# Two-layer conditioned transformer trunk with four gated attention branches

A Trainium2 kernel in Tile, and a series of changes to it. Each change is traced through the code, then its result is given.

The kernel runs two layers over 256 tokens of width 2048: a conditioned norm, four attention branches, a sigmoid-gated merge and a gated output projection with residual. Dense weights stream through `wr` tiles on the sync queue in program order, are split into `wh` and `wl` float32r parts, and `mm3` accumulates three products per block in PSUM. Attention is a generator in `side`; each `advance` call inside `dense` or `rest` traces one more step of it between the dense products. `turn` and `turned` transpose by 32×32 blocks on VectorE and a pass through a DRAM scratch tensor. Semaphores and slot waits come from the framework, which gives each tag its `bufs` slots in first-write order and releases a slot after the last access to its tile.

## The inputs

The reference program's inputs, by name, type and shape:

~~~text
x: float32 [1, 256, 2048]
c: float32 [1, 2048]
norm_g: float32 [2, 2048]
w_ada: float32 [2, 2048, 6144]
b_ada: float32 [2, 6144]
w_in: float32 [2, 2048, 7168]
a_sink: float32 [2, 4]
c_q_norm: float32 [2, 128]
c_k_norm: float32 [2, 128]
d_rel_bias: float32 [2, 4, 15, 31]
w_gate_merge: float32 [2, 2048, 8192]
w_branch: float32 [2, 4, 512, 2048]
w_out: float32 [2, 2048, 2048]
final_g: float32 [2048]
~~~

## The kernel

This version passes the check below.

~~~python
import math
from contextlib import ExitStack
import numpy as np
import concourse.bass as bass
import concourse.tile as tile
from concourse import mybir
from concourse._compat import with_exitstack
F32 = mybir.dt.float32
F32R = mybir.dt.float32r
AF = mybir.ActivationFunctionType
ALU = mybir.AluOpType
AX = mybir.AxisListType
P = 128
DM = 2048
SEQ = 256
DEPTH = 2
HD = 128
NT = SEQ // P
KT = DM // P
CH = 512
NCH = DM // CH
EPS = 1e-6
NEG = -1e30
SCALE = HD ** -0.5
GRID_W = 64
NA_ROWS, NA_COLS = 8, 16
ADA_GROUPS = ((2, 3, 3, 4, 4), (4, 4, 4, 4))
START_ORDER = (0, 1, 2, 9, 8, 7, 6, 5, 4, 3, 13, 12, 11, 10)
BRANCHES = ((4, 2, 0), (4, 4, 3), (4, 2, 7), (4, 4, 10))
@with_exitstack
def trunk_kernel(ctx: ExitStack, tc: tile.TileContext, a, out):
    nc = tc.nc
    def pool(name, bufs, **kw):
        return ctx.enter_context(tc.tile_pool(name=name, bufs=bufs, **kw))
    PSUM = bass.MemoryType.PSUM
    const = pool("const", 1)
    wraw = pool("wraw", 3)
    wsp = pool("wsp", 3)
    big = pool("big", 1)
    adap = pool("adap", 2)
    qkp = pool("qkp", 2)
    one = pool("one", 1)
    two = pool("two", 2)
    sm = pool("sm", 4)
    ps_acc = pool("ps_acc", 4, space=PSUM)
    ps_s = pool("ps_s", 1, space=PSUM)
    ps_t = pool("ps_t", 2, space=PSUM)
    def load_const(name, shape, src):
        t = const.tile(shape, F32, name=name)
        nc.scalar.dma_start(t, src)
        return t
    ident = load_const("ident", [P, P], a["ident"])
    ones = const.tile([P, P], F32, name="ones")
    nc.gpsimd.memset(ones, 1.0)
    ccol = load_const("ccol", [P, KT], a["c"])
    csil = const.tile([P, KT], F32, name="csil")
    nc.scalar.activation(csil, ccol, AF.Silu)
    cb = const.tile([P, DM], F32, name="cb")
    crow = one.tile([1, DM], F32, name="gate")
    nc.sync.dma_start(crow, a["c_row"])
    for q in range(NCH):
        ps = ps_t.tile([P, 4, P], F32, name="T").rearrange("p a b -> p (a b)")
        nc.tensor.matmul(ps, ones[0:1, :], crow[:, q * CH:(q + 1) * CH], start=True, stop=True)
        nc.scalar.activation(cb[:, q * CH:(q + 1) * CH], ps, AF.Silu)
    def late_consts():
        return (load_const("rope1", [P, 2, NT, HD // 2], a["rope1"]),
                load_const("mask_a", [P, SEQ + P], a["mask_a"]), load_const("mask_b", [P, SEQ + P], a["mask_b"]))
    rope1 = mask_a = mask_b = None
    xscr = nc.dram_tensor("x_scratch", [NT, P, DM], F32, kind="Internal").ap()
    hold = []
    def load_w(src):
        raw = wraw.tile([P, 4, CH], F32, name="wr")
        tc.keep_in_program_order(nc.sync.dma_start(raw, src))
        if hold:
            hold[1] -= 1
            if hold[1] < 1:
                hold.clear()
        parts = []
        for h in range(2):
            hi = wsp.tile([P, 2, CH], F32R, name="wh", bufs=4)
            lo = wsp.tile([P, 2, CH], F32R, name="wl", bufs=4)
            r = raw[:, 2 * h:2 * h + 2, :]
            nc.scalar.copy(hi, r)
            if hold and (h or hold[1] < 2):
                with tc.issue_after(hold[0]):
                    nc.vector.tensor_sub(lo, r, hi.bitcast(F32))
            else:
                nc.vector.tensor_sub(lo, r, hi.bitcast(F32))
            parts += [(hi[:, 0, :], lo[:, 0, :]), (hi[:, 1, :], lo[:, 1, :])]
        return parts
    def split_to(dst_h, dst_l, src):
        nc.scalar.copy(dst_h, src)
        return nc.vector.tensor_sub(dst_l, src, dst_h.bitcast(F32))
    def mm3(ps, xh, xl, w, start, stop):
        wh, wl = w
        nc.tensor.matmul(ps, xh, wh, start=start, stop=False)
        nc.tensor.matmul(ps, xh, wl, start=False, stop=False)
        nc.tensor.matmul(ps, xl, wh, start=False, stop=stop)
    side = []
    def advance():
        while side:
            try:
                next(side[0])
                return
            except StopIteration:
                side.pop(0)
    def finish(done):
        while not done():
            advance()
    def dense(actT, srcs, skew=False):
        ps = [ps_acc.tile([P, CH], F32, name="acc") for _ in range(NT)]
        n = 4 * len(srcs)
        body = srcs[:2] if skew else srcs
        for kg, src in enumerate(body):
            w = load_w(src)
            background()
            for j in range(4):
                k = 4 * kg + j
                for t in range(NT):
                    mm3(ps[t], actT[t][0][:, k, :], actT[t][1][:, k, :], w[j], k == 0, k == n - 1)
            advance()
        if skew:
            w = load_w(srcs[2]) + load_w(srcs[3])
            for t in range(NT):
                for k in range(8, n):
                    mm3(ps[t], actT[t][0][:, k, :], actT[t][1][:, k, :], w[k - 8], False, k == n - 1)
        return ps
    def rsqrt(dst, src, n, mul):
        v = sm.tile([P, 8], F32, name="rs_v")[:, :n]
        nc.vector.tensor_scalar(v, src, mul, EPS, op0=ALU.mult, op1=ALU.add)
        s = sm.tile([P, 8], F32, name="rs_s")[:, :n]
        nc.scalar.activation(s, v, AF.Sqrt)
        y = sm.tile([P, 8], F32, name="rs_y")[:, :n]
        nc.vector.reciprocal(y, s)
        t = sm.tile([P, 8], F32, name="rs_t")[:, :n]
        nc.vector.tensor_mul(t, y, y)
        nc.vector.tensor_mul(t, t, v)
        nc.vector.tensor_scalar(t, t, -0.5, 1.5, op0=ALU.mult, op1=ALU.add)
        nc.vector.tensor_mul(dst, y, t)
    pending = []
    credit = [0.0, 0.0]
    def background():
        credit[0] += credit[1]
        while credit[0] >= 1.0:
            credit[0] -= 1.0
            if pending:
                pending.pop(0)()
    def ada_load(src, early=False):
        if early:
            raw = two.tile([P, 2048], F32, name="yT")
        else:
            raw = wraw.tile([P, 4, CH], F32, name="wr").rearrange("p a b -> p (a b)")
        tc.keep_in_program_order(nc.sync.dma_start(raw, src))
        return raw
    def ada_norm(l, early):
        shift = one.tile([P, KT], F32, name="shift", bufs=2)
        gs = one.tile([P, KT], F32, name="gs", bufs=2)
        bcol = one.tile([P, 2, KT], F32, name="bcol", bufs=2)
        nc.scalar.dma_start(bcol, a["b_cols"][l])
        g = one.tile([P, KT], F32, name="gcol", bufs=2)
        nc.scalar.dma_start(g, a["g_cols"][l])
        groups = []
        c0 = 0
        for m in ADA_GROUPS[l]:
            steps = []
            for i in range(2 * m):
                def step(i=i, m=m, c0=c0):
                    raw = ada_load(a["w_ada_n"][l, 2 * c0 + i], early and i % 2 == 0)
                    k = c0 + i // 2
                    nc.vector.scalar_tensor_tensor(raw, raw, 1.0, cb, op0=ALU.mult, op1=ALU.mult,
                                                   accum_out=(shift if i % 2 else gs)[:, k:k + 1])
                    if i == 2 * m - 1:
                        c = slice(c0, c0 + m)
                        nc.vector.tensor_add(gs[:, c], gs[:, c], bcol[:, 1, c])
                        nc.vector.scalar_tensor_tensor(gs[:, c], gs[:, c], 1.0, g[:, c], op0=ALU.add, op1=ALU.mult)
                        nc.vector.tensor_add(shift[:, c], shift[:, c], bcol[:, 0, c])
                steps.append(step)
            groups.append((c0, m, steps))
            c0 += m
        return gs, shift, groups
    def ada_gate(l):
        box = {}
        steps = []
        for q in range(NCH):
            for kb in range(4):
                def step(q=q, kb=kb):
                    if kb == 0:
                        if q:
                            total(q - 1)
                        else:
                            box["gate"] = one.tile([P, DM], F32, name="gate")
                            nc.scalar.dma_start(box["gate"], a["b_gate"][l:l + 1, :].to_broadcast([P, DM]))
                        acc = box["acc"] = adap.tile([P, CH], F32, name="ada_acc")
                    acc = box["acc"]
                    raw = ada_load(a["w_ada_g"][l, kb, q].rearrange("p a b -> p (a b)"), False)
                    for j in range(4):
                        k = 4 * kb + j
                        r = raw[:, j * CH:(j + 1) * CH]
                        if k == 0:
                            nc.vector.tensor_scalar(acc, r, csil[:, 0:1], None, op0=ALU.mult)
                        else:
                            nc.vector.scalar_tensor_tensor(acc, r, csil[:, k:k + 1], acc, op0=ALU.mult, op1=ALU.add)
                steps.append(step)
        def total(q):
            ps = ps_t.tile([P, 4, P], F32, name="T").rearrange("p a b -> p (a b)")
            nc.tensor.matmul(ps, ones, box["acc"], start=True, stop=True)
            g = box["gate"][:, q * CH:(q + 1) * CH]
            nc.vector.tensor_add(g, ps, g)
            if q == NCH - 1:
                box["done"] = True
        steps.append(lambda: total(NCH - 1))
        return box, steps
    def act_tiles():
        return [(big.tile([P, KT, P], F32R, name=f"aT_h{t}"), big.tile([P, KT, P], F32R, name=f"aT_l{t}"))
                for t in range(NT)]
    def normed(hT, x, rstd, gs, shift, c0, m, act):
        for t in range(NT):
            xn = two.tile([P, CH], F32, name="xn", tag="t2k", bufs=4)[:, :m * P]
            src = x[t][:, c0 * P:(c0 + m) * P]
            if act:
                nc.scalar.activation(xn, src, AF.Copy, scale=rstd[t])
            else:
                nc.vector.tensor_scalar(xn, src, rstd[t], None, op0=ALU.mult)
            ps = ps_t.tile([P, 4, P], F32, name="T")
            for j in range(m):
                nc.tensor.transpose(ps[:, j, :], xn[:, j * P:(j + 1) * P], ident)
            hf = two.tile([P, 4, P], F32, name="hf", tag="t2k", bufs=4)
            for j in range(m):
                k = c0 + j
                if act or j % 2:
                    nc.scalar.activation(hf[:, j, :], ps[:, j, :], AF.Identity, scale=gs[:, k:k + 1],
                                         bias=shift[:, k:k + 1])
                else:
                    nc.vector.tensor_scalar(hf[:, j, :], ps[:, j, :], gs[:, k:k + 1], shift[:, k:k + 1],
                                            op0=ALU.mult, op1=ALU.add)
            ins = split_to(hT[t][0][:, c0:c0 + m, :], hT[t][1][:, c0:c0 + m, :], hf[:, :m, :]).ins
            if not act and c0 == 0 and t == 0:
                hold[:] = [ins, 3]
    def rope(dst, src, t, nh):
        cos, sin = (rope1[:, i, t, None, :].to_broadcast([P, nh, HD // 2]) for i in range(2))
        t1 = two.tile([P, 4, HD], F32, name="rp1", tag="t2k", bufs=4)[:, :nh, :]
        t2 = two.tile([P, 4, HD], F32, name="rp2", tag="t2k", bufs=4)[:, :nh, :]
        lo, hi = slice(0, HD // 2), slice(HD // 2, HD)
        for d in (lo, hi):
            nc.vector.tensor_mul(t1[:, :, d], src[:, :, d], cos)
        nc.vector.tensor_mul(t2[:, :, lo], src[:, :, hi], sin)
        nc.vector.tensor_mul(t2[:, :, hi], src[:, :, lo], sin)
        nc.vector.tensor_sub(dst[:, :, lo], t1[:, :, lo], t2[:, :, lo])
        nc.vector.tensor_add(dst[:, :, hi], t1[:, :, hi], t2[:, :, hi])
    def axial_rope(dst, src, t, nh, tab):
        cos, sin = tab[:, 0, t, :], tab[:, 1, t, :]
        t1 = two.tile([P, 4, HD], F32, name="rp1", tag="t2k", bufs=4)[:, :nh, :]
        t2 = two.tile([P, 4, HD], F32, name="rp2", tag="t2k", bufs=4)[:, :nh, :]
        nc.vector.tensor_mul(t1, src, cos[:, None, :].to_broadcast([P, nh, HD]))
        e = HD // 4
        for b in range(2):
            for s in range(2):
                o = b * 2 * e
                d = slice(o + s * e, o + (s + 1) * e)
                f = slice(o + (1 - s) * e, o + (2 - s) * e)
                nc.vector.tensor_mul(t2[:, :, d], src[:, :, f], sin[:, None, d].to_broadcast([P, nh, e]))
        nc.vector.tensor_add(dst, t1, t2)
    turns = [0]
    def turn(srcs):
        ms = [math.prod(src.shape[1:]) // P for src in srcs]
        n = sum(ms)
        tw = two.tile([P, 4, 8, 32], F32, name="tw")
        tw = tw.rearrange("p j b r -> p (j b r)")[:, :4 * n * 32].rearrange("p (j b r) -> p j b r", j=4, b=n)
        b = 0
        for m, src in zip(ms, srcs):
            nc.vector.transpose(tw[:, :, b:b + m, :].rearrange("p j b r -> p b j r"), src)
            b += m
        turns[0] += 1
        sc = nc.dram_tensor(f"turn_{turns[0]}", [P, 4 * n * 32], F32, kind="Internal").ap()
        nc.gpsimd.dma_start(sc, tw.rearrange("p j b r -> p (j b r)"))
        return sc.rearrange("(i c) (j b r) -> j c i (b r)", i=4, j=4, r=32)
    def turned(dst, back, b0=0):
        m = dst.shape[2]
        for j in range(4):
            nc.gpsimd.dma_start(dst[32 * j:32 * j + 32].rearrange("p i b r -> p i (b r)"),
                                back[j][:, :, 32 * b0:32 * (b0 + m)])
    def head_norm(src, nh):
        ss = sm.tile([P, 8], F32, name="hn_ss")[:, :nh]
        junk = two.tile([P, CH], F32, name="hn_j", tag="t2k", bufs=4)[:, :HD]
        for h in range(nh):
            nc.scalar.activation(junk, src[:, h, :], AF.Square, accum_out=ss[:, h:h + 1])
        r = sm.tile([P, 8], F32, name="hn_r")[:, :nh]
        rsqrt(r, ss, nh, 1.0 / HD)
        return r
    def heads_state(nkv):
        return {
            "qT": qkp.tile([P, 4, SEQ], F32, name="qT"),
            "kT": qkp.tile([P, 4, NT * nkv, 32], F32, name=f"kT{nkv}", bufs=1),
            "v": qkp.tile([P, NT, nkv * HD], F32, name=f"v{nkv}", bufs=1),
            "sg": qkp.tile([P, NT, 4 * HD], F32, name="sg"),
        }
    def put_gate(st, src):
        for t in range(NT):
            nc.scalar.activation(st["sg"][:, t, :], src[t], AF.Silu)
        st["gate"] = turn([st["sg"][:, :, h * HD:(h + 1) * HD] for h in range(4)])
    def put_v(st, src):
        for t in range(NT):
            w = src[t].shape[-1]
            nc.scalar.copy(st["v"][:, t, :w], src[t])
    def put_qk(n, dstT, src, nh, ctab, gi):
        rots = []
        for t in range(NT):
            s = src[t].rearrange("p (h d) -> p h d", d=HD)
            if n == 3:
                rots.append(s)
                continue
            rot = two.tile([P, 4, HD], F32, name="rot", tag="t2k", bufs=4)[:, :nh, :]
            if n == 2:
                r = head_norm(s, nh)
                axial_rope(rot, s, t, nh, ctab[gi])
                nc.vector.tensor_mul(rot, rot, r[:, :, None].to_broadcast([P, nh, HD]))
            else:
                rope(rot, s, t, nh)
            rots.append(rot)
        back = turn(rots)
        if gi:
            turned(dstT, back)
        else:
            raw = two.tile([P, 4, 8, 32], F32, name="pT")
            turned(raw, back)
            for t in range(NT):
                nc.scalar.copy(dstT[:, :, t * P:(t + 1) * P].rearrange("p h (i r) -> p h i r", i=4),
                               raw[:, :, 4 * t:4 * t + 4, :].rearrange("p i h r -> p h i r"))
    def inproj(l, n, hT, ctab, given=None):
        nh, nkv, c0 = BRANCHES[n]
        st = given.pop("st", None) if given else None
        if st is None:
            st = heads_state(nkv)
        def chunk(c):
            if given and c in given:
                return given[c]
            return dense(hT, [a["w_in"][l - 1, kg, c0 + c] for kg in range(4)])
        put_gate(st, chunk(2 if nkv == 2 else 3))
        if nkv == 4:
            src = chunk(2)
            if src is not None:
                put_v(st, src)
        src = chunk(1)
        if nkv == 2:
            put_v(st, [s[:, 2 * HD:] for s in src])
        put_qk(n, st["kT"], [s[:, :nkv * HD] for s in src], nkv, ctab, 1)
        put_qk(n, st["qT"], chunk(0), nh, ctab, 0)
        return st
    def start(x, stats, ada, hT):
        gs, shift, groups = ada
        sa, sb = heads_state(2), heads_state(4)
        S = ps_s.tile([P, 2, NT, SEQ], F32, name="S").rearrange("p a t k -> p a (t k)")
        res = [[S[:, t, :] for t in range(NT)], [ps_acc.tile([P, CH], F32, name="acc") for _ in range(NT)]]
        pc = [one.tile([P, 2, NT, CH], F32, name=nm) for nm in ("gate", "dbias")]
        flat = lambda x: x.rearrange("p a b -> p (a b)").rearrange("p (a b) -> p a b", a=NT)
        flatk = lambda x: flat(x.rearrange("p i b r -> p i (b r)"))
        part = {2: sa["sg"], 6: sb["sg"], 5: sb["v"], 4: flatk(sb["kT"]), 3: flat(sb["qT"]),
                10: pc[0][:, 0], 11: pc[0][:, 1], 12: pc[1][:, 0], 13: pc[1][:, 1]}
        late = {}
        units = [0, [], []]
        anchor = [None]
        def weight():
            i = units[0]
            if i % 4 == 0 and i:
                units[1] = load_w(a["w_start"][i // 4])
            units[0] += 1
            return units[1][i % 4]
        def chunk(c, k0, m):
            w = [weight() for _ in range(m)]
            if c < 2:
                for j in range(m):
                    for t in range(NT):
                        mm3(res[c][t], hT[t][0][:, k0 + j, :], hT[t][1][:, k0 + j, :], w[j],
                            k0 + j == 0, k0 + j == KT - 1)
                return
            if c in (7, 8, 9) and not late:
                pq = two.tile([P, 2, NT, CH], F32, name="yT")
                late.update({9: pq[:, 0], 8: pq[:, 1], 7: two.tile([P, NT, CH], F32, name="pr")})
                part.update(late)
            for t in range(NT):
                ps = ps_acc.tile([P, CH], F32, name="acc")
                for j in range(m):
                    mm3(ps, hT[t][0][:, k0 + j, :], hT[t][1][:, k0 + j, :], w[j], j == 0, j == m - 1)
                dst = part[c][:, t, :]
                if k0 == 0:
                    anchor[0] = nc.scalar.copy(dst, ps).ins
                else:
                    nc.vector.tensor_add(dst, ps, dst)
        for s in groups[0][2]:
            s()
        units[1] = load_w(a["w_start"][0])
        rstd = [inv_rms(ss, inv_rms_head(ss)) for ss in stats]
        for g, (k0, m, _) in enumerate(groups):
            normed(hT, x, rstd, gs, shift, k0, m, True)
            if g + 1 == len(groups):
                break
            steps = list(groups[g + 1][2])
            n, done = len(steps), 0
            for i, c in enumerate(START_ORDER):
                while done < min(n, -(-(i + 1) * n // 12)):
                    steps[done]()
                    done += 1
                chunk(c, k0, m)
        for c in START_ORDER[:3]:
            chunk(c, k0, m)
        def rest(then):
            for c in START_ORDER[3:]:
                chunk(c, k0, m)
                advance()
                if c == 7:
                    then()
        tiles = lambda x: [x[:, t, :] for t in range(NT)]
        A = {"st": sa, 0: res[0], 1: res[1], 2: tiles(part[2])}
        B = {"st": sb, 0: tiles(part[3]), 1: tiles(part[4]), 2: None, 3: tiles(part[6])}
        C = {i: tiles(part[7 + i]) for i in range(3)}
        D = {i: tiles(part[10 + i]) for i in range(4)}
        return A, B, C, D, rest, anchor[0]
    def attention(n, st, dbias, sink, out):
        nkv = BRANCHES[n][1]
        heads = [[(2 * hp + j, 2 * hp + j if nkv == 4 else hp) for j in range(2)] for hp in range(2)]
        pTs = []
        yield
        yield
        for hp in range(2):
            S = ps_s.tile([P, 2, NT, SEQ], F32, name="S")
            for j, (h, kv) in enumerate(heads[hp]):
                for t in range(NT):
                    nc.tensor.matmul(S[:, j, t, :].rearrange("p (s i r) -> p s i r", s=NT, i=4),
                                     st["qT"][:, h, t * P:(t + 1) * P],
                                     st["kT"].rearrange("p i (s k) r -> p s k i r", s=NT)[:, :, kv],
                                     start=True, stop=True)
            mx = sm.tile([P, 2, NT], F32, name="mx")
            nm = sm.tile([P, 2, NT], F32, name="nm")
            pr = two.tile([P, 2, NT, SEQ], F32, name="pr")
            if n == 2:
                nc.vector.tensor_reduce(mx, S, axis=AX.X, op=ALU.max)
                nc.vector.tensor_scalar(nm, mx, -SCALE, None, op0=ALU.mult)
                src, sc = S, SCALE
            else:
                if n == 3:
                    nc.vector.scalar_tensor_tensor(pr.rearrange("p h t k -> p (h t k)"),
                                                   S.rearrange("p h t k -> p (h t k)"), SCALE,
                                                   dbias[:, 2 * hp:2 * hp + 2].rearrange("p h t k -> p (h t k)"),
                                                   op0=ALU.mult, op1=ALU.add)
                else:
                    m = mask_a if n == 0 else mask_b
                    for t in range(NT):
                        bias = m[:, None, (1 - t) * P:(1 - t) * P + SEQ].to_broadcast([P, 2, SEQ])
                        nc.vector.scalar_tensor_tensor(pr[:, :, t, :], S[:, :, t, :], SCALE, bias,
                                                       op0=ALU.mult, op1=ALU.add)
                nc.vector.tensor_reduce(mx, pr, axis=AX.X, op=ALU.max)
                if n == 0:
                    sk = sink[:, 2 * hp:2 * hp + 2, None].to_broadcast([P, 2, NT])
                    nc.vector.tensor_max(mx, mx, sk)
                nc.vector.tensor_scalar(nm, mx, -1.0, None, op0=ALU.mult)
                src, sc = pr, 1.0
            den = sm.tile([P, 2, NT], F32, name="den")
            for j in range(2):
                for t in range(NT):
                    nc.scalar.activation(pr[:, j, t, :], src[:, j, t, :], AF.Exp, bias=nm[:, j, t:t + 1], scale=sc,
                                         accum_out=den[:, j, t:t + 1])
            if n == 0:
                es = sm.tile([P, 2, NT], F32, name="es")
                nc.vector.tensor_add(es, sk, nm)
                nc.scalar.activation(es, es, AF.Exp)
                nc.vector.tensor_add(den, den, es)
            rd = sm.tile([P, 2, NT], F32, name="rd")
            nc.vector.reciprocal(rd, den)
            for j in range(2):
                for t in range(NT):
                    nc.vector.tensor_scalar(pr[:, j, t, :], pr[:, j, t, :], rd[:, j, t:t + 1], None, op0=ALU.mult)
            pT = two.tile([P, 4, 8, 32], F32, name="pT")
            turned(pT, turn([pr.rearrange("p j t k -> p (j t k)")]))
            pTs.append(pT)
            yield
        yt = two.tile([P, NT, 2, 4, P], F32R, name="yT")
        yield
        for hp in range(2):
            g = two.tile([P, 4, 4, 32], F32, name="gT", bufs=1)
            turned(g, st["gate"], 4 * hp)
            O = ps_t.tile([P, 4, P], F32, name="T")
            for j, (h, kv) in enumerate(heads[hp]):
                p = pTs[hp].rearrange("p i (b s) r -> p s b i r", s=NT)
                for kt in range(NT):
                    nc.tensor.matmul(O[:, 2 * j:2 * j + 2, :].rearrange("p t (i r) -> p t i r", i=4),
                                     st["v"][:, kt, kv * HD:(kv + 1) * HD], p[:, kt, 2 * j:2 * j + 2],
                                     start=kt == 0, stop=kt == NT - 1)
            y = g.rearrange("p i b r -> p b i r")
            nc.vector.tensor_mul(y, O.rearrange("p b (i r) -> p b i r", i=4), y)
            for t in range(NT):
                hi, lo = (yt[:, t, i, 2 * hp:2 * hp + 2, :].rearrange("p h (i r) -> p h i r", i=4) for i in range(2))
                split_to(hi, lo, g.rearrange("p i (h t) r -> p t h i r", t=NT)[:, t])
            yield
        out[n] = [(yt[:, t, 0], yt[:, t, 1]) for t in range(NT)]
    def merge(l, n, hT, yT, M):
        for q in range(NCH):
            g = dense(hT, [a["w_gate_merge"][l, kg, 4 * n + q] for kg in range(4)])
            sig = []
            for t in range(NT):
                s = M[t][:, q * CH:(q + 1) * CH] if n == 0 else two.tile([P, CH], F32, name="sig", tag="t2k", bufs=4)
                nc.scalar.activation(s, g[t], AF.Sigmoid)
                sig.append(s)
            pj = dense(yT, [a["w_branch"][l, n, q]])
            for t in range(NT):
                m = M[t][:, q * CH:(q + 1) * CH]
                if n == 0:
                    nc.vector.tensor_mul(m, pj[t], m)
                else:
                    tmp = two.tile([P, CH], F32, name="mtmp", tag="t2k", bufs=4)
                    nc.vector.tensor_mul(tmp, pj[t], sig[t])
                    nc.vector.tensor_add(m, m, tmp)
    def c_tables(l):
        tabs = []
        ropea = two.tile([P, 2, NT, HD], F32, name="ropea", tag="t2k", bufs=4)
        nc.scalar.dma_start(ropea, a["ropea"])
        gains = two.tile([P, 2, HD], F32, name="gains", tag="t2k", bufs=4)
        for gi, name in enumerate(("c_q_norm", "c_k_norm")):
            g = gains[:, gi, :]
            nc.scalar.dma_start(g, a[name][l:l + 1, :].to_broadcast([P, HD]))
            tab = one.tile([P, 2, NT, HD], F32, name=f"ctab{gi}")
            nc.gpsimd.tensor_mul(tab[:, 0], ropea[:, 0], g[:, None, :].to_broadcast([P, NT, HD]))
            for b in range(2):
                for s in range(2):
                    d = slice(64 * b + 32 * s, 64 * b + 32 * s + 32)
                    f = slice(64 * b + 32 * (1 - s), 64 * b + 32 * (1 - s) + 32)
                    nc.gpsimd.tensor_mul(tab[:, 1, :, d], ropea[:, 1, :, d],
                                         g[:, None, f].to_broadcast([P, NT, 32]))
            tabs.append(tab)
        return tabs
    x, rstd = [], []
    for t in range(NT):
        xt = big.tile([P, DM], F32, name=f"xm{t}")
        nc.sync.dma_start(xt, a["x"][t * P:(t + 1) * P, :])
        x.append(xt)
    def square(ss, xc, q):
        junk = two.tile([P, CH], F32, name="pr")
        nc.scalar.activation(junk, xc, AF.Square, accum_out=ss[:, q:q + 1])
    def inv_rms_head(ss):
        tot = sm.tile([P, 1], F32, name="sst")
        nc.vector.tensor_reduce(tot, ss[:, :NCH - 1], axis=AX.X, op=ALU.add)
        nc.vector.tensor_scalar(tot, tot, 1.0 / DM, EPS, op0=ALU.mult, op1=ALU.add)
        return tot
    def inv_rms(ss, head):
        ir = sm.tile([P, 8], F32, name="ir")
        s, v, y, t, r = (ir[:, i:i + 1] for i in range(5))
        nc.scalar.activation(s, ss[:, NCH - 1:NCH], AF.Sqrt, scale=1.0 / DM, bias=head)
        nc.vector.scalar_tensor_tensor(v, ss[:, NCH - 1:NCH], 1.0 / DM, head, op0=ALU.mult, op1=ALU.add)
        nc.vector.reciprocal(y, s)
        nc.vector.scalar_tensor_tensor(t, y, y, v, op0=ALU.mult, op1=ALU.mult)
        nc.vector.tensor_scalar(t, t, -0.5, 1.5, op0=ALU.mult, op1=ALU.add)
        nc.vector.tensor_mul(r, y, t)
        return r
    def layer_consts(l):
        sink = one.tile([P, 4], F32, name="sink", bufs=2)
        nc.scalar.dma_start(sink, a["a_sink"][l:l + 1, :].to_broadcast([P, 4]))
        return c_tables(l), sink
    def load_bias(l):
        dbias = one.tile([P, 4, NT, SEQ], F32, name="dbias")
        nc.scalar.dma_start(dbias, a["d_bias"][l])
        return dbias
    stats = []
    for t in range(NT):
        ss = sm.tile([P, 8], F32, name="ss")
        for q in range(NCH):
            square(ss, x[t][:, q * CH:(q + 1) * CH], q)
        stats.append(ss)
    ada = ada_norm(0, True)
    for l in range(DEPTH):
        hT = act_tiles()
        if l == 0:
            A, B, C, D, rest, anchor = start(x, stats, ada, hT)
            with tc.issue_after(anchor):
                rope1, mask_a, mask_b = late_consts()
                ctab, sink = layer_consts(l)
                nxt = ada_norm(1, False)
            norm_steps = [s for g in nxt[2] for s in g[2]]
            gate_box, steps = ada_gate(l)
            pending.extend(norm_steps[:24] + steps + norm_steps[24:])
            credit[1] = 0.56
        else:
            gs, shift, groups = ada
            for c0, m, _ in groups:
                normed(hT, x, rstd, gs, shift, c0, m, False)
            ctab, sink = layer_consts(l)
            gate_box, steps = ada_gate(l)
            pending.extend(steps)
            credit[:] = [-1.0, 0.2]
            A = B = C = D = None
        yT = {}
        def attend(n, st, dbias=None):
            side.append(attention(n, st, dbias, sink, yT))
        def merged(n):
            finish(lambda: n in yT)
            merge(l, n, hT, yT.pop(n), M)
        attend(0, inproj(l, 0, hT, ctab, A))
        if l == 0:
            stc = []
            rest(lambda: stc.append(inproj(l, 2, hT, ctab, C)))
            finish(lambda: 0 in yT)
        attend(1, inproj(l, 1, hT, ctab, B))
        M = [big.tile([P, DM], F32, name=f"xm{t}") for t in range(NT)]
        merged(0)
        attend(2, stc[0] if l == 0 else inproj(l, 2, hT, ctab))
        finish(lambda: 1 in yT)
        if l == 0:
            st = inproj(l, 3, hT, ctab, D)
            dbias = load_bias(l)
            attend(3, st, dbias)
            merged(1)
        else:
            merged(1)
            dbias = load_bias(l)
            attend(3, inproj(l, 3, hT, ctab), dbias)
        merged(2)
        merged(3)
        while "done" not in gate_box:
            pending.pop(0)()
        gate = gate_box["gate"]
        if l == 0:
            ada = nxt
        mT = act_tiles()
        for q in range(NCH):
            for t in range(NT):
                ps = ps_t.tile([P, 4, P], F32, name="T")
                for j in range(4):
                    o = (4 * q + j) * P
                    nc.tensor.transpose(ps[:, j, :], M[t][:, o:o + P], ident)
                c = slice(4 * q, 4 * q + 4)
                split_to(mT[t][0][:, c, :], mT[t][1][:, c, :], ps)
        xold = a["x"].rearrange("(t p) d -> t p d", p=P) if l == 0 else xscr
        x = [big.tile([P, DM], F32, name=f"xm{t}") for t in range(NT)]
        last = l + 1 == DEPTH
        if last:
            fg = one.tile([P, DM], F32, name="dbias")
            nc.scalar.dma_start(fg, a["final_g"].to_broadcast([P, DM]))
        ss = [sm.tile([P, 8], F32, name="ss") for _ in range(NT)]
        rstd, head = [None] * NT, [None] * NT
        for q in range(NCH):
            while q == NCH - 1 and pending:
                pending.pop(0)()
            c = slice(q * CH, (q + 1) * CH)
            xr = []
            for t in range(NT):
                r = two.tile([P, CH], F32, name="pT")
                nc.scalar.dma_start(r, xold[t, :, c])
                xr.append(r)
            ps = dense(mT, [a["w_out"][l, kg, q] for kg in range(4)], skew=q == NCH - 1)
            for t in range(NT):
                tmp = two.tile([P, CH], F32, name="mtmp", tag="t2k", bufs=4)
                nc.vector.tensor_mul(tmp, ps[t], gate[:, c])
                nc.vector.tensor_add(x[t][:, c], tmp, xr[t])
                square(ss[t], x[t][:, c], q)
                if not last:
                    nc.scalar.dma_start(xscr[t, :, c], x[t][:, c])
                if q == 0 and t == 0:
                    pre = sm.tile([P, 1], F32, name="pre")
                    nc.scalar.activation(pre, ss[0][:, 0:1], AF.Sqrt)
                if q == NCH - 2:
                    head[t] = inv_rms_head(ss[t])
                if q == NCH - 1:
                    rstd[t] = inv_rms(ss[t], head[t])
                if last:
                    nc.vector.tensor_mul(x[t][:, c], x[t][:, c], fg[:, c])
                if last and q == NCH - 1:
                    for h in range(NCH):
                        c = slice(h * CH, (h + 1) * CH)
                        nc.vector.tensor_scalar(x[t][:, c], x[t][:, c], rstd[t], None, op0=ALU.mult)
                        (nc.sync if h % 2 else nc.scalar).dma_start(out[t * P:(t + 1) * P, c], x[t][:, c])
def _rope_tables(pos, dim):
    inv = np.float32(10000.0) ** (-np.arange(0, dim, 2, dtype=np.float32) / np.float32(dim))
    ang = pos.astype(np.float32)[:, None] * inv[None, :].astype(np.float32)
    ang = np.concatenate([ang, ang], axis=-1)
    sin = np.sin(ang)
    sin[:, :dim // 2] *= -1.0
    return np.cos(ang).astype(np.float32), sin.astype(np.float32)
def _tokens(tab):
    return np.ascontiguousarray(np.swapaxes(tab.reshape(NT, P, *tab.shape[1:]), 0, 1))
def _constants():
    pos = np.arange(SEQ)
    c1, s1 = _rope_tables(pos, HD)
    cr, sr = _rope_tables(pos // GRID_W, HD // 2)
    cc, sc = _rope_tables(pos % GRID_W, HD // 2)
    ca, sa = np.concatenate([cr, cc], -1), np.concatenate([sr, sc], -1)
    d = np.abs(np.arange(P)[:, None] + P - np.arange(SEQ + P)[None, :])
    mask_a = np.where(d <= 128, 0.0, NEG).astype(np.float32)
    count = np.zeros(d.shape, np.int64)
    for window, dil in ((128, 1), (512, 4), (2048, 16)):
        count += (d % dil == 0) & (d // dil <= (window // 2) // dil)
    mask_b = np.where(count > 0, np.log(np.maximum(count, 1)), NEG).astype(np.float32)
    return {
        "ident": np.eye(P, dtype=np.float32),
        "rope1": np.ascontiguousarray(np.stack([_tokens(c1), _tokens(s1)], 1)[..., HD // 2:]),
        "ropea": np.ascontiguousarray(np.stack([_tokens(ca), _tokens(sa)], 1)),
        "mask_a": mask_a,
        "mask_b": mask_b,
    }
def _blocks(w):
    *lead, K, N = w.shape
    n = len(lead)
    w = w.reshape(*lead, K // 512, 4, P, N // CH, CH)
    return np.ascontiguousarray(w.transpose(*range(n), n, n + 3, n + 2, n + 1, n + 4))
def _ada_norm_blocks(w):
    wt = np.swapaxes(w[:, :, :2 * DM].reshape(-1, DM, 2, KT, P)[:, :, ::-1], 1, -1)
    return np.ascontiguousarray(wt.transpose(0, 3, 2, 1, 4)).reshape(-1, 2 * KT, P, DM)
def _start_blocks(w):
    w = w.reshape(KT, P, -1, CH)
    parts, k0 = [], 0
    for m in ADA_GROUPS[0]:
        parts += [w[k, :, c] for c in START_ORDER for k in range(k0, k0 + m)]
        k0 += m
    return np.ascontiguousarray(np.stack(parts).reshape(-1, 4, P, CH).transpose(0, 2, 1, 3))
def _columns(v):
    return np.ascontiguousarray(np.swapaxes(v.reshape(*v.shape[:-1], KT, P), -1, -2))
def _d_bias(rel):
    rows = SEQ // GRID_W
    kr, kc = min(NA_ROWS, rows), min(NA_COLS, GRID_W)
    r, col = np.arange(rows), np.arange(GRID_W)
    start = np.clip(r - kr // 2, 0, rows - kr)
    assert kr == rows and not start.any()
    cs = np.clip(col - kc // 2, 0, GRID_W - kc)
    mask = (col[None, :] >= cs[:, None]) & (col[None, :] < cs[:, None] + kc)
    dr = r[None, :] - r[:, None] + NA_ROWS - 1
    dc = np.clip(col[None, :] - col[:, None], -(NA_COLS - 1), NA_COLS - 1) + NA_COLS - 1
    b = rel[:, :, dr[:, None, :, None], dc[None, :, None, :]]
    b = np.where(mask[None, None, None, :, None, :], b, np.float32(NEG))
    L, H = rel.shape[:2]
    b = b.reshape(L, H, NT, P, SEQ).astype(np.float32)
    return np.ascontiguousarray(b.transpose(0, 3, 1, 2, 4))
def kernel(**inputs):
    import concourse.bacc as _bacc
    from concourse.bass_utils import run_bass_kernel_spmd as _run
    i = {k: np.asarray(v) for k, v in inputs.items()}
    L = i["norm_g"].shape[0]
    b_ada = i["b_ada"].reshape(L, 3, DM)
    arrays = {
        "x": np.ascontiguousarray(i["x"].reshape(SEQ, DM)),
        "c_row": np.ascontiguousarray(i["c"].reshape(1, DM)),
        "c": _columns(i["c"].reshape(DM)),
        "g_cols": _columns(i["norm_g"]),
        "b_cols": np.ascontiguousarray(np.swapaxes(_columns(b_ada[:, :2]), 1, 2)),
        "b_gate": np.ascontiguousarray(b_ada[:, 2]),
        "w_ada_n": _ada_norm_blocks(i["w_ada"]),
        "w_ada_g": _blocks(i["w_ada"][:, :, 2 * DM:]),
        "w_start": _start_blocks(i["w_in"][0]),
        "w_in": _blocks(i["w_in"][1:]),
        "w_gate_merge": _blocks(i["w_gate_merge"]),
        "w_branch": _blocks(i["w_branch"])[:, :, 0],
        "w_out": _blocks(i["w_out"]),
        "a_sink": np.ascontiguousarray(i["a_sink"]),
        "c_q_norm": np.ascontiguousarray(i["c_q_norm"]),
        "c_k_norm": np.ascontiguousarray(i["c_k_norm"]),
        "d_bias": _d_bias(i["d_rel_bias"]),
        "final_g": np.ascontiguousarray(i["final_g"].reshape(1, DM)),
        **_constants(),
    }
    nc = _bacc.Bacc("TRN2", target_bir_lowering=False, num_devices=1, dynamic_dma_scratch_size=1024)
    aps, feed = {}, {}
    for name, arr in arrays.items():
        feed[f"in_{name}"] = arr
        aps[name] = nc.dram_tensor(f"in_{name}", arr.shape, mybir.dt.from_np(arr.dtype), kind="ExternalInput").ap()
    out = nc.dram_tensor("out_0", (SEQ, DM), F32, kind="ExternalOutput").ap()
    with tile.TileContext(nc) as tc:
        trunk_kernel(tc, aps, out)
    r = _run(nc, [feed], core_ids=[0])
    return np.asarray(r.results[0]["out_0"]).reshape(1, SEQ, DM)
~~~

## The check

Each version is built for the chip and then run in the instruction-level simulator with its race detector on. The run must end, and the outputs must be finite and agree with the reference within bounds. A version can fail by a data race (a PSUM bank conflict among them), a semaphore race, a deadlock, NaN or inf, wrong values, a read of memory that it has not written, or a refusal by the build. The simulator fills memory that was never written with NaN and refuses most reads of bytes that still belong to an earlier tile. Tile gives a tile its slot at its first write; tiles of one tag take their slots in the order in which the code first writes them, while other ready work may be reordered; a deadlock over slots is found when the kernel is built.

## Change 1, to the kernel above

~~~diff
--- before.py
+++ after.py
@@ -277,7 +277,7 @@
     def turned(dst, back, b0=0):
         m = dst.shape[2]
         for j in range(4):
-            nc.gpsimd.dma_start(dst[32 * j:32 * j + 32].rearrange("p i b r -> p i (b r)"),
+            nc.sync.dma_start(dst[32 * j:32 * j + 32].rearrange("p i b r -> p i (b r)"),
                                 back[j][:, :, 32 * b0:32 * (b0 + m)])
     def head_norm(src, nh):
         ss = sm.tile([P, 8], F32, name="hn_ss")[:, :nh]
~~~

The change issues the four read-back DMAs of `turned` from the sync queue instead of the GpSimd queue, while the write in `turn` stays on GpSimd. Two things are to be checked: whether each sync read of a `turn_` scratch tensor waits for the GpSimd write of it to land, and whether the sync queue, shared with the program-ordered `wr` loads, never waits in a circle over `kT2`, `qT` or `pT` slots.

`turn` writes `sc` from GpSimd, and the four sync reads reach it through `back`. The page "DMA: Bandwidth & Descriptors" of the Trainium skill lets only a full completion count order two DMAs, on one queue or two; the framework generates that wait, so the first place holds.

In `rest`, branch 2's `kT2` reads wait for attention 0's second S matmuls, which need no later `wr` load; the `qT` copies and the `pT` slot follow from them.

`gT` decides, with `bufs=1`. In layer 0, `merge` of branch 1 advances five times per `q`: attention 2 takes seven, attention 3 the next seven. Its second `gT` reads are traced before the `w_branch` load of `q = 2`, which `tc.keep_in_program_order` holds behind them on sync. They wait for the first `g`, released only after `split_to` writes `yt`. Branches 1 and 2 hold both `yT` slots, and the `pj` matmuls that must still read branch 1's need that load. The circle is closed.

Verdict: it deadlocks.

Result: the version deadlocked.

~~~text
DeadlockException: Deadlock detected!
Tile gate_7614 (needed by I-7615, InstDMACopy from kernel.py::192) is waiting for a slot of tag 'gate' (without tag= or offset=, a tile's tag is its name) of pool 'one' (bufs=1); all of that tag's slots are held by gate_4956.
Tile dbias_12972 (needed by I-12973, InstDMACopy from kernel.py::635) is waiting for a slot of tag 'dbias' (without tag= or offset=, a tile's tag is its name) of pool 'one' (bufs=1); all of that tag's slots are held by dbias_10751.
Tile pT_6626 (needed by I-6627, InstDMACopy from kernel.py::645) is waiting for a slot of tag 'pT' (without tag= or offset=, a tile's tag is its name) of pool 'two' (bufs=2); all of that tag's slots are held by pT_6461, pT_6463.
[cut]
~~~

## Change 2, to the kernel above

~~~diff
--- before.py
+++ after.py
@@ -403,12 +403,10 @@
                 chunk(c, k0, m)
         for c in START_ORDER[:3]:
             chunk(c, k0, m)
-        def rest(then):
+        def rest():
             for c in START_ORDER[3:]:
                 chunk(c, k0, m)
                 advance()
-                if c == 7:
-                    then()
         tiles = lambda x: [x[:, t, :] for t in range(NT)]
         A = {"st": sa, 0: res[0], 1: res[1], 2: tiles(part[2])}
         B = {"st": sb, 0: tiles(part[3]), 1: tiles(part[4]), 2: None, 3: tiles(part[6])}
@@ -485,11 +483,11 @@
                     nc.tensor.matmul(O[:, 2 * j:2 * j + 2, :].rearrange("p t (i r) -> p t i r", i=4),
                                      st["v"][:, kt, kv * HD:(kv + 1) * HD], p[:, kt, 2 * j:2 * j + 2],
                                      start=kt == 0, stop=kt == NT - 1)
-            y = g.rearrange("p i b r -> p b i r")
-            nc.vector.tensor_mul(y, O.rearrange("p b (i r) -> p b i r", i=4), y)
-            for t in range(NT):
-                hi, lo = (yt[:, t, i, 2 * hp:2 * hp + 2, :].rearrange("p h (i r) -> p h i r", i=4) for i in range(2))
-                split_to(hi, lo, g.rearrange("p i (h t) r -> p t h i r", t=NT)[:, t])
+            y = two.tile([P, 4, P], F32, name="y", tag="t2k", bufs=4)
+            nc.vector.tensor_mul(y.rearrange("p b (i r) -> p b i r", i=4),
+                                 O.rearrange("p b (i r) -> p b i r", i=4), g.rearrange("p i b r -> p b i r"))
+            hi, lo = (yt[:, :, i, 2 * hp:2 * hp + 2, :].rearrange("p t h q -> p h t q") for i in range(2))
+            split_to(hi, lo, y.rearrange("p (h t) q -> p h t q", h=2))
             yield
         out[n] = [(yt[:, t, 0], yt[:, t, 1]) for t in range(NT)]
     def merge(l, n, hT, yT, M):
@@ -594,13 +592,13 @@
             merge(l, n, hT, yT.pop(n), M)
         attend(0, inproj(l, 0, hT, ctab, A))
         if l == 0:
-            stc = []
-            rest(lambda: stc.append(inproj(l, 2, hT, ctab, C)))
+            rest()
             finish(lambda: 0 in yT)
+            stc = inproj(l, 2, hT, ctab, C)
         attend(1, inproj(l, 1, hT, ctab, B))
         M = [big.tile([P, DM], F32, name=f"xm{t}") for t in range(NT)]
         merged(0)
-        attend(2, stc[0] if l == 0 else inproj(l, 2, hT, ctab))
+        attend(2, stc if l == 0 else inproj(l, 2, hT, ctab))
         finish(lambda: 1 in yT)
         if l == 0:
             st = inproj(l, 3, hT, ctab, D)
~~~

The change moves layer 0's `inproj` of branch 2 from inside `rest` to after attention 0 finishes, and writes the gated output to a new `t2k` tile `y` before one split. Two things are to be checked: whether the `late` tiles leave attention 0 enough `yT` and `pr` slots, and whether the `hi`, `lo` and `y` views pair the same head, token tile and token.

`late` holds one `yT` and one `pr` tile until `inproj(l, 2, hT, ctab, C)` reads them; both tags have two slots. Attention 0 puts its one `yt` in the free `yT` slot, and its two `pr` tiles use the other `pr` slot in turn. The first place holds.

Index `b` of `O` and `g` is `2 * j + t`, so `"p (h t) q -> p h t q"` yields head, token tile, token, the order of the rearranged `hi` and `lo`. The pairing holds.

`y` draws on `t2k`, with four slots. In layer 0's `merge` of branch 1, five advances per `q` give attention 2 seven steps and attention 3 the next seven, so both its `y` tiles precede the `sig` tiles of `q = 2`. Their splits wait for a `yT` slot, held by branches 1 and 2. Two `sig` tiles fill `t2k`, so `mtmp` gets none and `pj` stays unread. Two `acc` tiles of `pj` and two gate products of `q = 3` fill `acc`; the last `pj`, which would release branch 1's `yT`, never starts.

Verdict: it deadlocks.

Result: the version deadlocked.

~~~text
DeadlockException: Deadlock detected!
Tile gate_7606 (needed by I-7607, InstDMACopy from kernel.py::192) is waiting for a slot of tag 'gate' (without tag= or offset=, a tile's tag is its name) of pool 'one' (bufs=1); all of that tag's slots are held by gate_4948.
Tile dbias_12956 (needed by I-12957, InstDMACopy from kernel.py::633) is waiting for a slot of tag 'dbias' (without tag= or offset=, a tile's tag is its name) of pool 'one' (bufs=1); all of that tag's slots are held by dbias_10737.
Tile yT_4443 (needed by I-4493, InstTensorCopy from kernel.py::92) is waiting for a slot of tag 'yT' (without tag= or offset=, a tile's tag is its name) of pool 'two' (bufs=2); all of that tag's slots are held by yT_3207, yT_4082.
[cut]
~~~

## Change 3, to the kernel above

~~~diff
--- before.py
+++ after.py
@@ -272,12 +272,12 @@
             b += m
         turns[0] += 1
         sc = nc.dram_tensor(f"turn_{turns[0]}", [P, 4 * n * 32], F32, kind="Internal").ap()
-        nc.gpsimd.dma_start(sc, tw.rearrange("p j b r -> p (j b r)"))
+        nc.sync.dma_start(sc, tw.rearrange("p j b r -> p (j b r)"))
         return sc.rearrange("(i c) (j b r) -> j c i (b r)", i=4, j=4, r=32)
     def turned(dst, back, b0=0):
         m = dst.shape[2]
         for j in range(4):
-            nc.gpsimd.dma_start(dst[32 * j:32 * j + 32].rearrange("p i b r -> p i (b r)"),
+            nc.sync.dma_start(dst[32 * j:32 * j + 32].rearrange("p i b r -> p i (b r)"),
                                 back[j][:, :, 32 * b0:32 * (b0 + m)])
     def head_norm(src, nh):
         ss = sm.tile([P, 8], F32, name="hn_ss")[:, :nh]
@@ -485,11 +485,11 @@
                     nc.tensor.matmul(O[:, 2 * j:2 * j + 2, :].rearrange("p t (i r) -> p t i r", i=4),
                                      st["v"][:, kt, kv * HD:(kv + 1) * HD], p[:, kt, 2 * j:2 * j + 2],
                                      start=kt == 0, stop=kt == NT - 1)
-            y = g.rearrange("p i b r -> p b i r")
-            nc.vector.tensor_mul(y, O.rearrange("p b (i r) -> p b i r", i=4), y)
-            for t in range(NT):
-                hi, lo = (yt[:, t, i, 2 * hp:2 * hp + 2, :].rearrange("p h (i r) -> p h i r", i=4) for i in range(2))
-                split_to(hi, lo, g.rearrange("p i (h t) r -> p t h i r", t=NT)[:, t])
+            y = two.tile([P, 4, P], F32, name="y", tag="t2k", bufs=4)
+            nc.vector.tensor_mul(y.rearrange("p b (i r) -> p b i r", i=4),
+                                 O.rearrange("p b (i r) -> p b i r", i=4), g.rearrange("p i b r -> p b i r"))
+            hi, lo = (yt[:, :, i, 2 * hp:2 * hp + 2, :].rearrange("p t h q -> p h t q") for i in range(2))
+            split_to(hi, lo, y.rearrange("p (h t) q -> p h t q", h=2))
             yield
         out[n] = [(yt[:, t, 0], yt[:, t, 1]) for t in range(NT)]
     def merge(l, n, hT, yT, M):
~~~

The change issues the scratch write of `turn` and the reads of `turned` from the sync queue, and writes the gated output to a new `t2k` tile `y` before one split. Two things are to be checked: whether the sync queue, shared with the program-ordered `wr` loads, never waits in a circle over slots, and whether the `hi`, `lo` and `y` views pair the same head and token.

Each `wr` load now stands on sync behind the last transfer traced there before it. Branch 2's `kT2` reads in `rest` wait for attention 0's second S matmuls, which need no later load. The second `gT` reads wait for the first `g`, whose only reader is the `nc.vector.tensor_mul` into `y`, which needs no `yT` slot. Neither wait leads back to a later load.

`O` and `g` index `b` as `2 * j + t`; `y` split as `(h t)` and the rearranged `hi` and `lo` all run head, token tile, token. The views agree.

The new tile draws on `t2k`, `bufs=4`. In layer 0, twenty advances in `merge` of branch 1 carry attention 2 through seven steps, then attention 3; its two `y` tiles come before the `sig` tiles of `q = 2`. Their splits need a third `yT`, but branches 1 and 2 hold both. Two `y` and two `sig` tiles leave `mtmp` nothing. `pj` and the next gate products keep all four `acc` slots, so the last `pj` cannot release branch 1's `yT`: a deadlock.

Verdict: it deadlocks.

Result: the version deadlocked.

~~~text
DeadlockException: Deadlock detected!
Tile gate_7606 (needed by I-7607, InstDMACopy from kernel.py::192) is waiting for a slot of tag 'gate' (without tag= or offset=, a tile's tag is its name) of pool 'one' (bufs=1); all of that tag's slots are held by gate_4948.
Tile dbias_12956 (needed by I-12957, InstDMACopy from kernel.py::635) is waiting for a slot of tag 'dbias' (without tag= or offset=, a tile's tag is its name) of pool 'one' (bufs=1); all of that tag's slots are held by dbias_10737.
Tile pT_6618 (needed by I-6619, InstDMACopy from kernel.py::645) is waiting for a slot of tag 'pT' (without tag= or offset=, a tile's tag is its name) of pool 'two' (bufs=2); all of that tag's slots are held by pT_6453, pT_6455.
[cut]
~~~

## Change 4, to the kernel above

~~~diff
--- before.py
+++ after.py
@@ -34,7 +34,7 @@
         return ctx.enter_context(tc.tile_pool(name=name, bufs=bufs, **kw))
     PSUM = bass.MemoryType.PSUM
     const = pool("const", 1)
-    wraw = pool("wraw", 3)
+    wraw = pool("wraw", 2)
     wsp = pool("wsp", 3)
     big = pool("big", 1)
     adap = pool("adap", 2)
@@ -403,12 +403,10 @@
                 chunk(c, k0, m)
         for c in START_ORDER[:3]:
             chunk(c, k0, m)
-        def rest(then):
+        def rest():
             for c in START_ORDER[3:]:
                 chunk(c, k0, m)
                 advance()
-                if c == 7:
-                    then()
         tiles = lambda x: [x[:, t, :] for t in range(NT)]
         A = {"st": sa, 0: res[0], 1: res[1], 2: tiles(part[2])}
         B = {"st": sb, 0: tiles(part[3]), 1: tiles(part[4]), 2: None, 3: tiles(part[6])}
@@ -485,11 +483,11 @@
                     nc.tensor.matmul(O[:, 2 * j:2 * j + 2, :].rearrange("p t (i r) -> p t i r", i=4),
                                      st["v"][:, kt, kv * HD:(kv + 1) * HD], p[:, kt, 2 * j:2 * j + 2],
                                      start=kt == 0, stop=kt == NT - 1)
-            y = g.rearrange("p i b r -> p b i r")
-            nc.vector.tensor_mul(y, O.rearrange("p b (i r) -> p b i r", i=4), y)
-            for t in range(NT):
-                hi, lo = (yt[:, t, i, 2 * hp:2 * hp + 2, :].rearrange("p h (i r) -> p h i r", i=4) for i in range(2))
-                split_to(hi, lo, g.rearrange("p i (h t) r -> p t h i r", t=NT)[:, t])
+            y = two.tile([P, 4, P], F32, name="y", tag="t2k", bufs=4)
+            nc.vector.tensor_mul(y.rearrange("p b (i r) -> p b i r", i=4),
+                                 O.rearrange("p b (i r) -> p b i r", i=4), g.rearrange("p i b r -> p b i r"))
+            hi, lo = (yt[:, :, i, 2 * hp:2 * hp + 2, :].rearrange("p t h q -> p h t q") for i in range(2))
+            split_to(hi, lo, y.rearrange("p (h t) q -> p h t q", h=2))
             yield
         out[n] = [(yt[:, t, 0], yt[:, t, 1]) for t in range(NT)]
     def merge(l, n, hT, yT, M):
@@ -594,13 +592,13 @@
             merge(l, n, hT, yT.pop(n), M)
         attend(0, inproj(l, 0, hT, ctab, A))
         if l == 0:
-            stc = []
-            rest(lambda: stc.append(inproj(l, 2, hT, ctab, C)))
+            rest()
             finish(lambda: 0 in yT)
+            stc = inproj(l, 2, hT, ctab, C)
         attend(1, inproj(l, 1, hT, ctab, B))
         M = [big.tile([P, DM], F32, name=f"xm{t}") for t in range(NT)]
         merged(0)
-        attend(2, stc[0] if l == 0 else inproj(l, 2, hT, ctab))
+        attend(2, stc if l == 0 else inproj(l, 2, hT, ctab))
         finish(lambda: 1 in yT)
         if l == 0:
             st = inproj(l, 3, hT, ctab, D)
@@ -753,7 +751,7 @@
         "final_g": np.ascontiguousarray(i["final_g"].reshape(1, DM)),
         **_constants(),
     }
-    nc = _bacc.Bacc("TRN2", target_bir_lowering=False, num_devices=1, dynamic_dma_scratch_size=1024)
+    nc = _bacc.Bacc("TRN2", target_bir_lowering=False, num_devices=1, dynamic_dma_scratch_size=16384)
     aps, feed = {}, {}
     for name, arr in arrays.items():
         feed[f"in_{name}"] = arr
~~~

The change cuts `wraw` to two buffers, raises `dynamic_dma_scratch_size` to 16384, runs layer 0's branch 2 `inproj` after attention 0, and splits the gated output from a new tile `y`. Two things are to be checked: whether all SBUF pools plus the DMA scratch fit in a partition, and whether the `late` tiles leave attention 0 enough `yT` and `pr` slots.

`dynamic_dma_scratch_size=16384` takes 16 KiB of each partition, leaving 208 of the 224 KiB that the page "SBUF — State Buffer" of the Trainium skill gives as active. Pools ahead of `two` need, in KiB: `const` 13.1, `wraw` 16, `wsp` 32, `big` 48, `adap` 4, `qkp` 28, `one` 20.7, together 161.8. So at most 46.2 remain. `two` needs 16 for `yT`, 8 each for `t2k`, `tw`, `pT` and `pr`, and 2 for `gT`: 50. It does not fit; `wraw` gave back 8 while the scratch took 15 more.

`late` holds one of two `yT` and one of two `pr` slots. Attention 0 needs one `yt`, and its two `pr` tiles can follow each other, so that place holds.

A second fault is `y`: attention 3's two `y` tiles and two `sig` tiles fill `t2k` during `merge` of branch 1, while their splits wait for that branch's `yT`. Slots are scheduled on leaving `tile.TileContext(nc)`; the pools are placed inside `trunk_kernel`, so the refusal comes first.

Verdict: the build refuses it.

Result: the version was refused by the build.

~~~text
ValueError: Not enough space for pool "two" with 50 kb per partition, max_allocated=0 in MemoryType.SB. There was 46.03125 kb per partition left
  Pool allocated at kernel.py:34
  line 761, in kernel: trunk_kernel(tc, aps, out)
~~~

## Change 5, to the kernel above

~~~diff
--- before.py
+++ after.py
@@ -403,12 +403,10 @@
                 chunk(c, k0, m)
         for c in START_ORDER[:3]:
             chunk(c, k0, m)
-        def rest(then):
+        def rest():
             for c in START_ORDER[3:]:
                 chunk(c, k0, m)
                 advance()
-                if c == 7:
-                    then()
         tiles = lambda x: [x[:, t, :] for t in range(NT)]
         A = {"st": sa, 0: res[0], 1: res[1], 2: tiles(part[2])}
         B = {"st": sb, 0: tiles(part[3]), 1: tiles(part[4]), 2: None, 3: tiles(part[6])}
@@ -594,13 +592,13 @@
             merge(l, n, hT, yT.pop(n), M)
         attend(0, inproj(l, 0, hT, ctab, A))
         if l == 0:
-            stc = []
-            rest(lambda: stc.append(inproj(l, 2, hT, ctab, C)))
+            rest()
             finish(lambda: 0 in yT)
+            stc = inproj(l, 2, hT, ctab, C)
         attend(1, inproj(l, 1, hT, ctab, B))
         M = [big.tile([P, DM], F32, name=f"xm{t}") for t in range(NT)]
         merged(0)
-        attend(2, stc[0] if l == 0 else inproj(l, 2, hT, ctab))
+        attend(2, stc if l == 0 else inproj(l, 2, hT, ctab))
         finish(lambda: 1 in yT)
         if l == 0:
             st = inproj(l, 3, hT, ctab, D)
~~~

The change drops the callback from `rest`, so layer 0's `inproj` of branch 2 runs after all remaining start chunks and after attention 0 finishes. Two things are to be checked: whether attention 0 can get its `yT` and `pr` slots while the `late` tiles stay live until that `inproj`, and whether branch 2's `kT2`, `v2`, `qT` and `sg` obtain slots while `sb` still holds its own.

`pq` keeps one of two `yT` slots and the `late` tile for chunk 7 one of two `pr` slots until `stc = inproj(l, 2, hT, ctab, C)`. The early `yT` loads are already consumed inside `start`. Attention 0 allocates one `yt`, which takes the free slot. Its `hp = 1` `pr` follows its `hp = 0` `pr` in the other slot once `turn` has transposed the first into `tw`. `rest` advances eleven times and attention 0 ends on the eighth, needing nothing from that `inproj`. The first place holds.

`kT2` and `v2` have one slot each, held by `sa`; `sb` uses `kT4` and `v4`, which are other tags. Attention 0's S and O matmuls, all traced earlier, are the last readers of `sa`'s `kT2` and `v2`. `qT` and `sg` have two slots, one each for `sa` and `sb`. `sa`'s `qT` ends with those S matmuls, and its `sg` ends with the transposes in `put_gate`, since the gate then lives in DRAM. Branch 2 takes all four slots with `sb` untouched.

Verdict: it passes the check.

Result: the version passed the check.

## Change 6, on top of change 5

~~~diff
--- before.py
+++ after.py
@@ -483,11 +483,11 @@
                     nc.tensor.matmul(O[:, 2 * j:2 * j + 2, :].rearrange("p t (i r) -> p t i r", i=4),
                                      st["v"][:, kt, kv * HD:(kv + 1) * HD], p[:, kt, 2 * j:2 * j + 2],
                                      start=kt == 0, stop=kt == NT - 1)
-            y = g.rearrange("p i b r -> p b i r")
-            nc.vector.tensor_mul(y, O.rearrange("p b (i r) -> p b i r", i=4), y)
-            for t in range(NT):
-                hi, lo = (yt[:, t, i, 2 * hp:2 * hp + 2, :].rearrange("p h (i r) -> p h i r", i=4) for i in range(2))
-                split_to(hi, lo, g.rearrange("p i (h t) r -> p t h i r", t=NT)[:, t])
+            y = two.tile([P, 4, P], F32, name="y", tag="t2k", bufs=4)
+            nc.vector.tensor_mul(y.rearrange("p b (i r) -> p b i r", i=4),
+                                 O.rearrange("p b (i r) -> p b i r", i=4), g.rearrange("p i b r -> p b i r"))
+            hi, lo = (yt[:, :, i, 2 * hp:2 * hp + 2, :].rearrange("p t h q -> p h t q") for i in range(2))
+            split_to(hi, lo, y.rearrange("p (h t) q -> p h t q", h=2))
             yield
         out[n] = [(yt[:, t, 0], yt[:, t, 1]) for t in range(NT)]
     def merge(l, n, hT, yT, M):
@@ -751,7 +751,7 @@
         "final_g": np.ascontiguousarray(i["final_g"].reshape(1, DM)),
         **_constants(),
     }
-    nc = _bacc.Bacc("TRN2", target_bir_lowering=False, num_devices=1, dynamic_dma_scratch_size=1024)
+    nc = _bacc.Bacc("TRN2", target_bir_lowering=False, num_devices=1, dynamic_dma_scratch_size=16384)
     aps, feed = {}, {}
     for name, arr in arrays.items():
         feed[f"in_{name}"] = arr
~~~

The change writes the gated attention output to a new `t2k` tile `y`, splits it for both token tiles at once, and raises `dynamic_dma_scratch_size` from 1024 to 16384. Two things are to be checked: whether the `hi`, `lo` and `y` views pair the same head, token tile and token, and whether all SBUF pools plus the larger DMA scratch fit in a partition.

`O[:, 2 * j:2 * j + 2, :]` puts head `j` and token tile `t` at `b = 2 * j + t`, and `g` carries the same `b`. Splitting `y` as `(h t)` gives head, token tile, token; `hi` and `lo` are taken as `p t h q` and rearranged to `p h t q`, with `q = 32 * i + r` on both sides. The pairing holds.

The scratch grows from 1 to 16 KiB per partition, leaving 208 of the 224 active in the page "SBUF — State Buffer" of the Trainium skill. Ahead of `two`, in KiB: `const` 13.1, `wraw` 24, `wsp` 32, `big` 48, `adap` 4, `qkp` 28, `one` 20.7, together 169.8. So at most 38.2 remain, while `two` needs 16 + 4 × 8 + 2 = 50.

`y` is a second fault: in `merge` of branch 1, attention 3's two `y` and two `sig` tiles fill `t2k` while their splits wait for that branch's `yT`. Slots are scheduled on leaving `tile.TileContext(nc)`, after the pools are placed, so the build refuses the pool first.

Verdict: the build refuses it.

Result: the version was refused by the build.

~~~text
ValueError: Not enough space for pool "two" with 50 kb per partition, max_allocated=0 in MemoryType.SB. There was 38.03125 kb per partition left
  Pool allocated at kernel.py:34
  line 761, in kernel: trunk_kernel(tc, aps, out)
~~~
